# A change to a kernel

A Trainium2 kernel in raw Bass. Each change is traced through the code before it is run; then its result is given, and at the end why.

## The inputs

From the reference program:

~~~python
D_MODEL = 1024
BATCH = 1
SEQ = 512
DEPTH = 2
DEC_BATCH = 8
DEC_SEQ = 4
PAST_LEN = 1024
PAGE_SIZE = 128
N_MIXERS = 2
N_SSM_LAYERS = (DEPTH + 1) // 2
N_ATTN_LAYERS = DEPTH // 2
SSM_GROUP = 16
SSM_GROUPS = D_MODEL // SSM_GROUP
SSM_STATE = 64
SWA_GROUPS = ((128, 1), (512, 4), (2048, 16))
N_SWA_GROUPS = len(SWA_GROUPS)
SWA_HEADS = 8
SWA_HEAD_DIM = 64
SWA_WIDTH = SWA_HEADS * SWA_HEAD_DIM
Q_BLOCK = 128
N_MEM = 256
MEM_HEADS = 4
MEM_HEAD_DIM = D_MODEL // MEM_HEADS
D_FF = -(-8 * D_MODEL // (3 * 256)) * 256
RMS_EPS = 1e-6
LOG_STEP_MIN = math.log(1e-3)
LOG_STEP_MAX = math.log(1e-1)
kernel_name = 'hybrid_s5_dilated_swa_memxattn_step'
~~~

The reference program's inputs, by name, type and shape:

~~~text
x_prompt: float32 [1, 512, 1024]
x_sample: float32 [8, 4, 1024]
mem_prompt: float32 [1, 256, 1024]
state_ssm_re: float32 [1, 8, 64, 64]
state_ssm_im: float32 [1, 8, 64, 64]
cache_swa0_k: float32 [1, 8, 128, 8, 64]
cache_swa0_v: float32 [1, 8, 128, 8, 64]
cache_swa1_k: float32 [1, 8, 512, 8, 64]
cache_swa1_v: float32 [1, 8, 512, 8, 64]
cache_swa2_k: float32 [1, 8, 1024, 8, 64]
cache_swa2_v: float32 [1, 8, 1024, 8, 64]
cache_mem_k: float32 [2, 8, 256, 4, 256]
cache_mem_v: float32 [2, 8, 256, 4, 256]
norm_mix_g: float32 [2, 1024]
norm_mem_g: float32 [2, 1024]
norm_memin_g: float32 [2, 1024]
norm_ffn_g: float32 [2, 1024]
ssm_lambda_re: float32 [1, 64, 64]
ssm_lambda_im: float32 [1, 64, 64]
ssm_b_re: float32 [1, 64, 64, 16]
ssm_b_im: float32 [1, 64, 64, 16]
ssm_c_re: float32 [1, 64, 16, 64]
ssm_c_im: float32 [1, 64, 16, 64]
ssm_d: float32 [1, 1024]
ssm_log_step: float32 [1, 64]
ssm_w_glu: float32 [1, 1024, 1024]
ssm_b_glu: float32 [1, 1024]
attn_w_qkv: float32 [1, 1024, 4608]
attn_q_norm_g: float32 [1, 3, 64]
attn_k_norm_g: float32 [1, 3, 64]
attn_w_o: float32 [1, 512, 1024]
mem_w_q: float32 [2, 1024, 1024]
mem_w_kv: float32 [2, 1024, 2048]
mem_q_norm_g: float32 [2, 256]
mem_k_norm_g: float32 [2, 256]
mem_w_o: float32 [2, 1024, 1024]
ffn_w_in: float32 [2, 1024, 5632]
ffn_w_out: float32 [2, 2816, 1024]
~~~

## The kernel

This version passes the check below. Parts that the changes do not touch are left out, as marked.

~~~python
from contextlib import ExitStack
import numpy as np
import concourse.bass as bass
from concourse import mybir
F32 = mybir.dt.float32
F32R = mybir.dt.float32r
I32 = mybir.dt.int32
ALU = mybir.AluOpType
ACT = mybir.ActivationFunctionType
AX = mybir.AxisListType.X
P = 128
D = 1024
KT = D // P
SEQ, DB, DS = 512, 8, 4
NS = DB * DS
T = SEQ + NS
HT = T // 2
NM, MH, MD = 256, 4, 256
# ... lines 19 to 25 left out
FT = FF // P
SH, SD, SW = 8, 64, 512
NG = 3
RUNIT = 256
EPS = 1e-6
BIG = -1e30
UW = 11 * RUNIT
def hybrid_step(nc, a, o):
    with ExitStack() as ctx:
        names = {}
        def S(name):
            if name not in names:
                names[name] = ctx.enter_context(nc.semaphore(name))
            return names[name]
        class Lane:
            def __init__(self, eng, own):
                self.e, self.own, self.n, self.last = eng, own, {}, None
            def did(self, ins, sem=None):
                sem = sem or self.own
                ins.then_inc(S(sem), 1)
                self.n[sem] = self.n.get(sem, 0) + 1
                self.last = (sem, self.n[sem])
            def settle(self):
                if self.last:
                    self.e.wait_ge(S(self.last[0]), self.last[1])
            def need(self, sem, value):
                self.e.wait_ge(S(sem), value)
# ... lines 53 to 56 left out
        def rounded(name, buf, n, first=0):
            return nc.alloc_sbuf_tensor_at(name, [P, n], F32R, offset=at[buf] + 4 * first)
        ps = ctx.enter_context(nc.psum_tensor("ps", [P, 8, 512], F32))
# ... lines 60 to 65 left out
        ring = sb("ring", 2 * UW)
        mKT0 = sb("mKT", 2 * KT * NM)
        mV0 = sb("mV", 2 * 2 * D)
# ... lines 69 to 71 left out
        AR = 26944
        arena = sb("arena", AR)
# ... lines 74 to 81 left out
        items, units = {}, {}
        held, uses, turn_of, newest = set(), [0] * 8, [0], [0]
        def item(*key):
# ... lines 85 to 88 left out
            items[key] = newest[0] = bank + 8 * uses[bank]
            uses[bank] += 1
        def hold(*key):
            item(*key)
            held.add(items[key] % 8)
        def release(*key):
            held.discard(items[key] % 8)
# ... lines 96 to 99 left out
        def unit(*key, slot=None):
            unit_at[0] += 1
            if slot is not None and unit_at[0] % 2 != slot:
                unit_at[0] += 1
            units[key] = unit_at[0]
# ... lines 105 to 110 left out
        def ends(n=None):
            m = newest[0]
            unit_end[unit_at[0]] = (f"bank_full{m % 8}", m // 8 + 1)
# ... lines 114 to 118 left out
        def fill(pe, key):
            n = items[key]
# ... lines 121 to 123 left out
        def filled(key, ins):
            ins.then_inc(S(f"bank_full{items[key] % 8}"), 1)
        def full(L, key):
            n = items[key]
            L.e.wait_ge(S(f"bank_full{n % 8}"), n // 8 + 1)
            return ps[:, n % 8, :]
        def free(L, key, ins):
            n = items[key]
            ins.then_inc(S(f"bank_free{n % 8}"), 1)
            L.last = (f"bank_free{n % 8}", n // 8 + 1)
        def landed(e, key):
            n = items[key]
            e.wait_ge(S(f"bank_free{n % 8}"), n // 8 + 1)
        def uslot(key, kt):
            n = units[key]
            return ring[:, (n % 2) * UW:(n % 2) * UW + kt * RUNIT].rearrange("p (k c) -> p k c", k=kt)
        def uready(pe, key):
            n = units[key]
            pe.wait_ge(S(f"w_full{n % 2}"), wcount(n))
        for i in range(2):
            item("par", i)
        for f in range(KT):
# ... lines 146 to 162 stand in the diff
        plan_memkv(0, 1)
        item("par", 2)
        for i in range(2):
            item("cT", i)
        for j in range(1, 4):
            plan_kv(0, j)
        plan_four("U", 0)
        plan_four("Q", 0)
        plan_kv(0, 4)
        plan_four("W", 0)
        plan_kv(0, 5, 0)
        plan_four("K", 0)
        for k in range(NB):
            if k in (0, 1):
                plan_kv(0, 6 + k, 0)
# ... lines 178 to 191 left out
        def plan_resid(name):
            for j in range(4):
                unit(name, j, 0, slot=0 if (name, j) == ("glu", 0) else None)
                for m in range(2):
# ... lines 196 to 203 stand in the diff
        def plan_keys(l, b):
            for i in range(4):
                item("skT", l, b, i)
            if b >= 1:
                item("ssT", l, b - 1)
        KEYS = (((0,), (1, 2), ()), ((3,), (4,), (5,)), ((6,), (7,), ()), ((), (), ()))
        def plan_memattn(l):
            for h in range(MH):
                unit("mq", l, h)
# ... lines 213 to 219 left out
                ends()
# ... lines 221 to 248 left out
            for j in range(4):
                unit(f"mo{l}", j, 0)
# ... lines 251 to 255 left out
                if j % 2:
                    ends()
        def plan_ffn(l):
            for u in range(FT):
                unit("fi", l, u)
# ... lines 261 to 263 left out
            for j in range(4):
                for s in range(2):
                    unit(f"fo{l}", j, s)
# ... lines 267 to 271 left out
        def plan_swa():
            for n in range(24):
                if n % 2 == 0:
                    unit("qkv", n // 2)
                item("qk", n, 0)
                item("qk", n, 1)
                if n % 2:
                    ends()
# ... lines 280 to 288 left out
            for u in range(12, 18):
                unit("qkv", u)
# ... lines 291 to 299 left out
                ends()
# ... lines 301 to 393 left out
        memT = hflat[:, 4 * T:4 * T + KT * NM].rearrange("p (f m) -> p f m", f=KT)
        mnat = mV0[:, 2 * D:].rearrange("p (c n) -> p c n", c=2)
        mk = sb("mk", KT * RUNIT)
# ... lines 397 to 404 left out
        def g_mem(l, f):
            return gcol[:, 16 + 8 * l + f:17 + 8 * l + f]
        def g_memin(l, f):
            return gcol[:, 32 + 8 * l + f:33 + 8 * l + f]
# ... lines 409 to 420 left out
        def load_unit(sp, src, key, kt, rows, cols):
            n = units[key]
            free_at = unit_before(n)
            if free_at:
                sp.wait_ge(S(free_at[0]), free_at[1])
            sp.dma_start(uslot(key, kt), src[rows, cols].rearrange("(k p) n -> p k n", p=P)) \
              .then_inc(S(f"w_full{n % 2}"), 16)
        def cols(j):
            return slice(j * RUNIT, (j + 1) * RUNIT)
# ... lines 430 to 693 left out
        def pool_qb(L, k, parts=range(2)):
# ... lines 695 to 744 left out
        def v_stats_x(L):
            L.need("rx_sums", 1)
            L.ts(rx, rx, 1.0 / D, EPS, ALU.mult, ALU.add, sem="rx_ms")
# ... lines 748 to 975 left out
        def pe_k(pe, k):
# ... lines 977 to 980 left out
            for i2 in range(2):
                b = [fill(pe, ("K", k, 2 * i2 + r)) for r in range(2)]
                for g in range(4):
                    gp = 4 * i2 + g
                    for j, ca in enumerate((CAr, CAi)):
# ... lines 986 to 991 left out
        def pe_y(pe, k, i2):
# ... lines 993 to 1013 left out
            for g in range(4):
                gp = 4 * i2 + g
                for j, ca in enumerate((CAr, CAi)):
# ... lines 1017 to 1057 left out
        def sp_final(sp):
# ... lines 1059 to 1062 left out
                  .then_inc(q, 16)
            landed(sp, ("fin", 1))
            for i in range(2):
                v = o[12 + i][0].rearrange("b (g r) p -> (b g) (r p)", r=2)
                for t in range(2):
# ... lines 1068 to 1079 stand in the diff
            L.ts(mss[:, 8:10], mss[:, 8:10], 1.0 / D, EPS, ALU.mult, ALU.add, sem="mss_ms")
            L.need("mss_sqrt", 1)
            L.recip(mss[:, 8:10], mss[:, 8:10])
            L.settle()
# ... lines 1084 to 1090 stand in the diff
                b = fill(pe, ("memT", l, f2))
                for q in range(4):
# ... lines 1093 to 1098 stand in the diff
                pe_kv(pe, l, j)
# ... lines 1100 to 1111 stand in the diff
                b = fill(pe, ("mkT", l, j - 1))
                for q in range(4):
                    ins = t.transpose(b[:, P * q:P * q + P], kout[:, q % 2, P * (q // 2):P * (q // 2) + P], ident[:])
                filled(("mkT", l, j - 1), ins)
        def a_value(L, l, jj):
            b = full(L, ("kv", l, 4 + jj))
            free(L, ("kv", l, 4 + jj), nc.scalar.activation(
                mV[:, l, :, 256 * jj:256 * jj + 256], b[:, :].rearrange("p (c n) -> p c n", c=2), ACT.Copy))
        def a_memkv(L, l, last=8):
# ... lines 1121 to 1134 stand in the diff
                    b = full(L, ("kv", l, j))
                    if 4 * l + j > 0:
                        L.need("mk_ready", 4 * l + j)
                    free(L, ("kv", l, j), s.activation(kraw.rearrange("p c n -> p (c n)"), b[:, :], ACT.Copy))
                    L.settle()
                    for c in range(2):
                        L.settle()
                        L.did(s.activation(scr[:], kraw[:, c], ACT.Square, accum_out=st[:, c:c + 1]))
                    L.settle()
                    L.did(s.activation(st[:, 2:4], st[:, 0:2], ACT.Sqrt, bias=epst[:], scale=1.0 / MD), "mk_sqrt")
# ... lines 1145 to 1154 left out
        def pool_key(L, j):
# ... lines 1156 to 1167 left out
            if j:
                L.need("mk_out", 16 * j)
# ... lines 1170 to 1172 left out
            for c in range(2):
                L.settle()
                L.did(g.tensor_scalar(kout[:, c], kraw[:, c], st[:, 4 + c:5 + c], None, ALU.mult))
            L.settle()
            L.did(g.tensor_tensor(kout, kout, mkg[:, 0:MD].unsqueeze(1).to_broadcast([P, 2, MD]), ALU.mult), "mk_ready")
# ... lines 1178 to 1183 stand in the diff
                if j == 0:
                    landed(L.e, ("mkT", 0, 3))
                L.settle()
                for c in range(2):
                    L.did(v.scalar_tensor_tensor(out=kout[:, c], in0=kraw[:, c], scalar=st[:, 4 + c:5 + c],
                                                 in1=mkg[:, MD * l:MD * l + MD], op0=ALU.mult, op1=ALU.mult),
                          "mk_ready" if c else None)
                b = full(L, ("mkT", l, j))
                free(L, ("mkT", l, j), v.tensor_copy(mKT[:, l, 2 * j:2 * j + 2].rearrange("p f m -> p (f m)"), b[:, :]))
        def load_resid(sp, w, name, nu, kt):
            for j in range(4):
                for s in range(nu):
                    load_unit(sp, w, (name, j, s), kt, slice(P * kt * s, P * kt * (s + 1)), cols(j))
        def pe_resid(pe, name, kt, src):
            for j in range(4):
                uready(pe, (name, j, 0))
                w = uslot((name, j, 0), kt)
                for m in range(2):
                    keys = [(name, 2 * j + m, h) for h in range(2)]
                    b = [fill(pe, key) for key in keys]
                    for k in range(kt):
                        last = [nc.tensor.matmul(b[h][:, 0:HT], w[:, k, P * m:P * m + P], src[:, k, half(h)],
                                                 start=(k == 0), stop=(k == kt - 1)) for h in range(2)]
                    for key, ins in zip(keys, last):
                        filled(key, ins)
        def v_resid(L, name, k, after=None, gain=None, late=0):
            for m in range(KT):
# ... lines 1211 to 1216 left out
                if m >= 1:
                    v_sum_squares(L, k, m - 1)
                    if m - 1 >= late:
                        v_low(L, k, m - 1, m - 1 - late, gain)
            v_sum_squares(L, k, KT - 1)
            v_low(L, k, KT - 1, KT - 1 - late, gain)
            for m in range(late):
                v_low(L, k, m, KT - late + m, gain)
        def h_home(k):
            return hhi if k in (0, 3) else hff
        def v_low(L, k, m, n, gain):
            L.need("h_hi", KT * (0, 1, None, 2, 3)[k] + n + 1)
            L.did(nc.vector.scalar_tensor_tensor(out=hlo[:, m], in0=xT[:, m], scalar=gain(m),
                                                 in1=h_home(k)[:, m].bitcast(F32), op0=ALU.mult, op1=ALU.subtract), "h_lo")
# ... lines 1231 to 1236 left out
        def a_square(L, name, k, m):
            if name == "glu":
                L.need("x_glu", 2 * m + 2)
            else:
                landed(L.e, (name, m, 0))
                landed(L.e, (name, m, 1))
            if m >= 2:
                L.need("ss_used", (KT - 1) * k + max(1, m - 2))
            L.did(nc.scalar.activation(squares(k, m), xT[:, m], ACT.Square), "sq_ready")
        def a_high(L, k, m, gain):
            L.did(nc.scalar.activation(h_home(k)[:, m], xT[:, m], ACT.Copy, scale=gain(m)), "h_hi")
        def a_tiles(L, name, k, gain, before=None, late=0):
            for m in range(KT):
                if before:
                    before(m)
                a_square(L, name, k, m)
                if name == "glu" and m == 0:
                    full(L, ("glu", KT - 1, 1))
                if m >= late:
                    a_high(L, k, m, gain)
            if late:
                full(L, (name, KT - 1, 1))
            for m in range(late):
                a_high(L, k, m, gain)
# ... lines 1261 to 1266 left out
        def a_norm(L, k):
            for h in range(2):
                b = full(L, ("ssq", k, h))
                free(L, ("ssq", k, h), nc.scalar.activation(rstd[:, half(h)], b[:, 0:HT], ACT.Sqrt, bias=epst[:],
                                                            scale=1.0 / D))
# ... lines 1272 to 1276 left out
        def v_floor(L, k):
            for h in range(2):
                b = full(L, ("ssq", k, h))
                free(L, ("ssq", k, h), nc.vector.tensor_scalar(rstd[:, half(h)], b[:, 0:HT], EPS / D, EPS * EPS,
                                                               ALU.mult, ALU.add))
        sgb = arena[:, 24592:24592 + 2 * T].rearrange("p (i t) -> p i t", i=2)
        yhi = rounded("y_hi_r", "arena", KT * T, 6400)[:].rearrange("p (k t) -> p k t", k=KT)
        ylo = rounded("y_lo_r", "arena", KT * T, 6400 + KT * T)[:].rearrange("p (k t) -> p k t", k=KT)
        glu_hi = [rounded(f"glu{i}_hi_r", "arena", KT * RUNIT, i * KT * RUNIT)[:].rearrange("p (k c) -> p k c", k=KT)
                  for i in range(2)]
        glu_ring = rounded("glu_lo_r", "ring", 2 * UW)
        def glu_lo(j):
            n = units[("glu", j, 0)] % 2
            return glu_ring[:, n * UW:n * UW + KT * RUNIT].rearrange("p (k c) -> p k c", k=KT)
        def a_gsplit(L, j):
            uready(L.e, ("glu", j, 0))
            if j == 1:
                full(L, ("U", NB - 1, 3))
            elif j >= 2:
                full(L, ("glu", 2 * j - 3, 1))
            L.did(nc.scalar.activation(glu_hi[j % 2], uslot(("glu", j, 0), KT), ACT.Copy), "g_hi")
        def v_gsplit(L, j):
            L.need("g_hi", j + 1)
            L.did(nc.vector.tensor_tensor(glu_lo(j), uslot(("glu", j, 0), KT), glu_hi[j % 2].bitcast(F32), ALU.subtract),
# ... lines 1301 to 1305 left out
        def v_ylow(L):
            for m in range(KT):
                L.need("y_hi", m + 1)
                L.did(nc.vector.tensor_tensor(ylo[:, m], hT[:, m], yhi[:, m].bitcast(F32), ALU.subtract), "y_lo")
        def pe_glu(pe):
            for j in range(4):
                pe.wait_ge(S("g_split"), j + 1)
                w = [glu_hi[j % 2], glu_lo(j)]
                for m in range(2):
                    keys = [("glu", 2 * j + m, h) for h in range(2)]
                    b = [fill(pe, key)[:, 0:HT] for key in keys]
                    for k in range(KT):
                        if (j, m) == (0, 0):
                            pe.wait_ge(S("y_lo"), k + 1)
                        last = mm3_halves(b, w, k, slice(P * m, P * m + P), yhi[:, k], ylo[:, k], k == 0, k == KT - 1)
                    for key, ins in zip(keys, last):
                        filled(key, ins)
        def a_glu(L):
            for m in range(KT):
                if m % 2 == 0 and m < 6:
                    a_gsplit(L, m // 2 + 1)
                for h in range(2):
                    b = full(L, ("glu", m, h))
                    n = 2 * m + h
# ... lines 1330 to 1335 stand in the diff
                    v_gsplit(L, m // 2 + 1)
                for h in range(2):
# ... lines 1338 to 1343 stand in the diff
        hhi = rounded("h_hi_r", "hT", KT * T)[:].rearrange("p (k t) -> p k t", k=KT)
        hlo = rounded("h_lo_r", "arena", KT * T)[:].rearrange("p (k t) -> p k t", k=KT)
        alo = rounded("act_lo_r", "arena", FT * T, ACT0)[:].rearrange("p (k t) -> p k t", k=FT)
        WS0 = ACT0 + FT * T
        WP = KT * RUNIT
        wsp = [rounded("w_parts0_r", "arena", 2 * WP, WS0)[:].rearrange("p (i n) -> p i n", i=2),
               rounded("w_parts1_r", "hT", 2 * WP)[:].rearrange("p (i n) -> p i n", i=2)]
        HF0 = WS0 + 2 * WP
        hff = rounded("h_ffn_r", "arena", KT * T, HF0)[:].rearrange("p (k t) -> p k t", k=KT)
        sqf = arena[:, HF0 + KT * T:HF0 + KT * T + 2 * T].rearrange("p (i t) -> p i t", i=2)
        sgf = sqf
        sq2 = arena[:, HF0 + KT * T + 2 * T:HF0 + KT * T + 4 * T].rearrange("p (i t) -> p i t", i=2)
        sqt = arena[:, 14976:14976 + 2 * T].rearrange("p (i t) -> p i t", i=2)
        rq = sqt[:, 0]
        MR = KT * NM // T
        def ahi(l, k):
            if k < 2 * MR:
                base = (mK_r, mV_r)[k // MR]
                o_ = KT * NM * l + T * (k % MR)
                return base[:, o_:o_ + T]
            return hlo[:, k - 2 * MR] if k < 2 * MR + KT else hff[:, k - 2 * MR - KT]
        def sp_ffn(sp, l):
            wv = a["ffn_w_in"][l].rearrange("(k p) (h n) -> p k h n", p=P, h=2)
            def put(u, n, i=None):
                lo = u * P if i is None else (2 * i + u) * P
                src = wv[:, :, :, lo:lo + P] if i is None else wv[:, :, :, bass.ts(2 * i + u, P)]
                for h in range(2):
                    sp.dma_start(ring[:, (n % 2) * UW:(n % 2) * UW + KT * RUNIT].rearrange(
                        "p (k h c) -> p k h c", k=KT, h=2)[:, :, h], src[:, :, h]).then_inc(S(f"w_full{n % 2}"), 8 * 2)
            for u in range(2):
                n = units[("fi", l, u)]
                sp.wait_ge(S(unit_end[n - 2][0]), unit_end[n - 2][1])
                put(u, n)
            with sp.Fori(1, FT // 2) as i:
                for u in range(2):
                    n = units[("fi", l, u)]
# ... lines 1380 to 1383 left out
        def w_raw(l, key):
            if len(key) == 1:
                return uslot(("fi", l, key[0]), KT)
            return uslot((f"fo{l}", key[0], key[1]), FT // 2)[:, :, P * key[2]:P * key[2] + P]
        def w_part(q, i, key):
            kt, c = (KT, RUNIT) if len(key) == 1 else (FT // 2, P)
            return wsp[q % 2][:, i, 0:kt * c].rearrange("p (k c) -> p k c", k=kt)
        def piece_used(e, l, key, i=0):
            if len(key) == 1:
                m = items[("fi", l, key[0], 3)]
            elif key[1] == 1:
                m = items[(f"fo{l}", 2 * key[0] + key[2], 1)]
# ... lines 1396 to 1398 left out
            e.wait_ge(S(f"bank_full{m % 8}"), i + (m // 8 + 1))
        out_pieces = [(j, s, m) for j in range(4) for s in range(2) for m in range(2)]
        def a_split(L, l, key, i=0, reuse=True):
            q = piece(l, key)
            if len(key) == 1:
                n = units[("fi", l, key[0])]
                L.e.wait_ge(S(f"w_full{n % 2}"), 32 * i + wcount(n))
                if reuse:
                    m = items[("fi", l, key[0], 3)]
                    L.e.wait_ge(S(f"bank_full{m % 8}"), i + m // 8)
            else:
                uready(L.e, (f"fo{l}", key[0], key[1]))
# ... lines 1411 to 1413 left out
        def v_split(L, l, key, i=0):
            q = piece(l, key)
            L.e.wait_ge(S(f"w_hi{q % 2}"), i + (q // 2 + 1))
            nc.vector.tensor_tensor(w_part(q, 1, key), w_raw(l, key), w_part(q, 0, key).bitcast(F32), ALU.subtract) \
              .then_inc(S(f"w_split{q % 2}"), 1)
        def mm3_halves(outs, w, k, cs, xhi, xlo, start, stop):
            t = nc.tensor
            for n, (wp, x) in enumerate(((w[0], xhi), (w[0], xlo), (w[1], xhi))):
                last = [t.matmul(outs[h], wp[:, k, cs], x[:, half(h)], start=start and n == 0, stop=stop and n == 2)
                        for h in range(2)]
            return last
        def pe_ffn(pe, l):
            def unit_step(u, i):
# ... lines 1427 to 1429 left out
                first = u == 0 and isinstance(i, int)
                for j in range(2):
                    pair = [items[("fi", l, u, 2 * j + h)] for h in range(2)]
                    for m in pair:
                        pe.wait_ge(S(f"bank_free{m % 8}"), i + m // 8)
                    for k in range(KT):
                        if first and j == 0:
                            pe.wait_ge(S("h_lo"), KT * (2 * l + 1) + k + 1)
                        last = mm3_halves([ps[:, m % 8, 0:HT] for m in pair], w, k, slice(P * j, P * j + P),
                                          hff[:, k], hlo[:, k], k == 0, k == KT - 1)
                    for m, ins in zip(pair, last):
                        ins.then_inc(S(f"bank_full{m % 8}"), 1)
                    if first and j == 0:
# ... lines 1443 to 1448 left out
            for j, s, mm in out_pieces:
# ... lines 1450 to 1453 left out
                b = [fill(pe, key) if s == 0 else ps[:, items[key] % 8, :] for key in keys]
                for k in range(FT // 2):
# ... lines 1456 to 1458 left out
                    last = mm3_halves([x[:, 0:HT] for x in b], w, k, slice(0, P), ahi(l, tile), alo[:, tile],
                                      s == 0 and k == 0, s == 1 and k == FT // 2 - 1)
                if s == 1:
                    for key, ins in zip(keys, last):
                        filled(key, ins)
                else:
                    last[1].then_inc(S("half_used"), 1)
        def a_ffn(L, l):
            last = FT // 2 - 1
# ... lines 1468 to 1502 left out
        def v_ffn(L, l):
            last = FT // 2 - 1
# ... lines 1505 to 1507 left out
            def unit_step(u, i, final=False):
# ... lines 1509 to 1518 left out
                for j in range(4):
                    m, h = items[("fi", l, u, j)], half(j % 2)
                    L.e.wait_ge(S(f"bank_full{m % 8}"), i + (m // 8 + 1))
# ... lines 1522 to 1577 left out
        ring_r = rounded("ring_r", "ring", 2 * UW)
# ... lines 1579 to 1592 left out
        def mw_used(e, l, n):
            m = items[("mq", l, n, 3) if n < MH else (f"mo{l}", 2 * (n - MH) + 1, 1)]
            e.wait_ge(S(f"bank_full{m % 8}"), m // 8 + 1)
        def a_wsplit(L, l, n):
            q = 2 * MH * l + n
            uready(L.e, ("mq", l, n) if n < MH else (f"mo{l}", n - MH, 0))
            if n % MH >= 2:
                mw_used(L.e, l, n - 2)
            elif n == MH:
                full(L, ("ssT", l, DB - 1))
            elif n > MH:
                full(L, ("so", l))
            nc.scalar.activation(mw_part(l, n, 0), mw_raw(l, n), ACT.Copy).then_inc(S(f"mw_hi{q % 2}"), 1)
# ... lines 1606 to 1626 left out
        def sp_cache(sp, l):
            for n in range(2 * DB):
                b = n % DB
                if n >= NCK:
                    if n - NCK < DB:
                        m = items[("skT", l, n - NCK, 3)]
                        sp.wait_ge(S(f"bank_full{m % 8}"), m // 8 + 1)
# ... lines 1634 to 1643 left out
                elif n < 2 and l == 1:
                    m = items[("sA", 1) if n == 0 else ("bo", 1)]
                    sp.wait_ge(S(f"bank_full{m % 8}"), m // 8 + 1)
                src = a["cache_mem_k" if n < DB else "cache_mem_v"][l, b].rearrange("(c p) h n -> p c (h n)", p=P)
                sp.dma_start(ck[:, n % NCK], src).then_inc(S(f"ck{n % NCK}"), 16)
        def pe_memattn(pe, l):
# ... lines 1650 to 1655 left out
            for h in range(MH):
                w = pe_wready(pe, l, h)
                for d in range(2):
# ... lines 1659 to 1664 left out
                    for n in range(KT):
# ... lines 1666 to 1668 left out
                        last = mm3_halves(b, w, k, slice(P * d, P * d + P), hhi[:, k], hlo[:, k], n == 0, n == KT - 1)
# ... lines 1670 to 1768 left out
            for j in range(4):
                w = pe_wready(pe, l, MH + j)
                for m in range(2):
                    keys = [(f"mo{l}", 2 * j + m, h) for h in range(2)]
                    b = [fill(pe, key)[:, 0:HT] for key in keys]
                    for k in range(KT):
                        last = mm3_halves(b, w, k, slice(P * m, P * m + P), xhi[:, k], hhi[:, k], k == 0, k == KT - 1)
# ... lines 1776 to 1928 left out
                    free(L, ("sp", l), v.tensor_copy(own(pz), b[:, 0:256].rearrange("p (r b t) -> p r b t", b=DB, t=DS)))
# ... lines 1930 to 1967 left out
        VS = 7 * SW
        slot = [arena[:, VS * i:VS * i + VS].rearrange("p (c n) -> p c n", c=7) for i in range(4)]
# ... lines 1970 to 2093 left out
        def pe_qkv(pe):
# ... lines 2095 to 2116 left out
            for n in range(24):
# ... lines 2118 to 2122 left out
                for k in range(KT):
                    if n == 0:
                        pe.wait_ge(S("s_lo"), k + 1)
                    last = mm3_halves(b, w, k, slice(P * d, P * d + P), hhi[:, k], slo[:, k], k == 0, k == KT - 1)
# ... lines 2127 to 2140 left out
            for u in range(12, 18):
# ... lines 2142 to 2155 left out
                for c in range(2):
                    for k in range(KT):
                        for m, (x, y) in enumerate(passes):
                            last = [t.matmul(b[i][:, 256 * c:256 * c + 256], x[:, k, tsl(2 * i + c)], y[:, k, :],
# ... lines 2160 to 2162 left out
        def a_qkv(L):
# ... lines 2164 to 2178 left out
            for n in range(24):
# ... lines 2180 to 2182 left out
                for h in range(2):
                    b = full(L, ("qk", n, h))
                    L.did(s.activation(sqq[:, n % 2, half(h)], b[:, 0:HT], ACT.Square), "qk_sq")
                    free(L, ("qk", n, h), s.activation(qk_home(n)[:, half(h)], b[:, 0:HT], ACT.Copy,
                                                       scale=(g_sq, g_sk)[kind](g)))
# ... lines 2188 to 2197 left out
            for u in range(12, 18):
# ... lines 2199 to 2209 left out
                for i in range(2):
                    b = full(L, ("qkv", u, i))
                    for c in range(2):
                        ins = s.activation(dst[:, 2 * i + c], b[:, 256 * c:256 * c + 256], ACT.Copy,
                                           scale=rx[:, 2 * i + c:2 * i + c + 1])
# ... lines 2215 to 2274 left out
        def a_first_h(L):
            full(L, ("fo0", KT - 1, 1))
            for m in range(KT):
# ... lines 2278 to 2280 left out
                L.did(nc.scalar.activation(residues(hhi[:, m, 0:SEQ]), by_residue(xT[:, m, 0:SEQ]), ACT.Copy,
                                           scale=g_mix(1, m)))
# ... lines 2283 to 2415 left out
        def swa_rows(sp, c, b, lo, hi, sem):
            if lo is not None:
                sp.dma_start(lo[:, 0:SW], a[f"cache_swa0_{c}"][0, b].rearrange("p h n -> p (h n)")).then_inc(sem, 16)
# ... lines 2419 to 2425 left out
        def sp_swacache(sp):
            for n in range(2 * DB):
# ... lines 2428 to 2436 left out
                elif n >= 12:
                    if n < 14:
                        sp.wait_ge(S("pv_half"), 1)
                    else:
                        m = items[("bo", 0)]
                        sp.wait_ge(S(f"bank_full{m % 8}"), m // 8 + 1)
                elif n >= 4:
                    m = items[("bkT", n - 4, 6)]
                    sp.wait_ge(S(f"bank_full{m % 8}"), m // 8 + 1)
                x = slot[n % 4].rearrange("p c n -> p (c n)")
                swa_rows(sp, "k" if n < DB else "v", b, x[:, 0:5 * SW], x[:, 5 * SW:], S(f"slot{n % 4}"))
        def slot_ready(e, n):
            e.wait_ge(S(f"slot{n % 4}"), 64 * (n // 4 + 1))
# ... lines 2450 to 2453 left out
        def scores_done(e, b):
            if b % 4 == 3:
                m = items[("sA", b // 4)]
                e.wait_ge(S(f"bank_full{m % 8}"), m // 8 + 1)
# ... lines 2458 to 2610 left out
        def a_sattn(L):
# ... lines 2612 to 2616 left out
            def weights(s):
                L.need("bnmx_ready", s + 1)
                L.did(s_.activation(sx[:, s], sx[:, s], ACT.Exp, bias=sa[:, 42 + s:43 + s], scale=SS,
# ... lines 2620 to 2639 left out
        yo = arena[:, 17000:17000 + 2 * D].rearrange("p (i n) -> p i n", i=2)
# ... lines 2641 to 2669 left out
        def a_ahead(L, l):
            def step(m):
                if m in (2, 4):
                    a_wsplit(L, l, MH + 1 + m // 2)
# ... lines 2674 to 2684 left out
        def _(sp):
            sp_params(sp)
            load_unit(sp, a["mem_w_kv"][0], ("kv", 0, 0), KT, slice(0, D), cols(0))
            sp_states(sp)
            load_unit(sp, a["mem_w_kv"][0], ("kv", 0, 1), KT, slice(0, D), cols(1))
            sp_x8(sp, 0)
            sp_r8(sp)
            for j in range(2, 6):
                load_unit(sp, a["mem_w_kv"][0], ("kv", 0, j), KT, slice(0, D), cols(j))
                if j < 6:
                    sp.wait_ge(S("mk_ready"), j - 1)
                    sp.dma_start(o[10][0, 0].rearrange("(c p) h n -> p c h n", p=P)[:, :, j - 2], kout) \
                      .then_inc(S("mk_out"), 16)
            for k in range(NB):
                if k + 1 < NB:
                    sp_x8(sp, k + 1)
                if k < 2:
                    load_unit(sp, a["mem_w_kv"][0], ("kv", 0, 6 + k), KT, slice(0, D), cols(6 + k))
                elif k == 2:
                    load_unit(sp, a["ssm_w_glu"][0], ("glu", 0, 0), KT, slice(0, D), cols(0))
                sp_toeplitz(sp, k)
            for i in range(2):
                landed(sp, ("yT", NB - 1, 1, i))
            load_unit(sp, a["ssm_w_glu"][0], ("glu", 1, 0), KT, slice(0, D), cols(1))
# ... lines 2709 to 2720 stand in the diff
                    load_resid(sp, a["attn_w_o"][0], "wo", 1, 4)
                for h in range(MH):
                    load_unit(sp, a["mem_w_q"][l], ("mq", l, h), KT, slice(0, D), cols(h))
                load_resid(sp, a["mem_w_o"][l], f"mo{l}", 1, KT)
# ... lines 2725 to 2729 left out
            sp.wait_ge(S("mk_out"), 16 * 8)
        @block.gpsimd
        def _(pool):
# ... lines 2733 to 2744 left out
            for l in range(2):
                for j in range(4, 8):
                    landed(pool, ("kv", l, j))
# ... lines 2748 to 2757 left out
        def _(sc):
# ... lines 2759 to 2770 left out
            for k in range(NB):
# ... lines 2772 to 2777 left out
                    a_taps(L, k + 1)
                a_yT(L, k)
                if k + 2 < NB:
                    a_norm8(L, k + 2)
# ... lines 2782 to 2790 stand in the diff
            a_ffn(L, 0)
            a_first_h(L)
            a_qkv(L)
            a_attn(L)
            a_sattn(L)
            a_tiles(L, "wo", 3, lambda m: g_mem(1, m), late=4)
            a_wsplit(L, 1, 0)
            a_memattn(L, 1)
            a_tiles(L, "mo1", 4, lambda m: g_ffn(1, m), a_ahead(L, 1))
# ... lines 2800 to 2803 left out
        def _(vv):
# ... lines 2805 to 2816 left out
            v_decay(L)
            v_rotations(L, 0, 6)
            for k in range(NB):
                v_turned(L, k)
                v_ca(L, k)
# ... lines 2822 to 2830 stand in the diff
            v_memattn(L, 0)
            v_resid(L, "mo0", 1, v_ahead(L, 0), lambda m: g_ffn(0, m))
            v_norm(L, 1)
            v_ffn(L, 0)
            v_first_h(L)
# ... lines 2836 to 2840 left out
            v_resid(L, "wo", 3, None, lambda m: g_mem(1, m), late=4)
# ... lines 2842 to 2848 left out
        def _(pe):
            pe.wait_ge(S("consts_ready"), 1)
            pe_setup(pe)
            pe_memkv(pe, 0, 1)
# ... lines 2853 to 2860 left out
            for k in range(NB):
# ... lines 2862 to 2865 left out
                pe_y(pe, k, 0)
                if k + 1 < NB:
                    pe_w(pe, k + 1)
                pe_y(pe, k, 1)
                if k + 1 < NB:
# ... lines 2871 to 2876 stand in the diff
            pe_ffn(pe, 0)
            pe_qkv(pe)
            pe_attn(pe)
            pe_sattn(pe)
            pe_resid(pe, "wo", 4, hT)
# ... lines 2882 to 2887 left out
def kernel(**inputs):
# ... lines 2889 to 2894 left out
    for name, value in inputs.items():
# ... lines 2896 to 2898 left out
    outs = [nc.dram_tensor(f"out_{i}_dram", shape, _mybir.dt.float32, kind="ExternalOutput").ap()
            for i, shape in enumerate(_OUTS)]
# ... lines 2901 to 2903 left out
~~~

## The check

Each version is built for the chip and then run in the instruction-level simulator with its race detector on. The run must end, and the outputs must be finite and agree with the reference within bounds. A version can fail by a data race, a semaphore race, a deadlock, NaN or inf, wrong values, a read of memory that it has not written, or a refusal by the build. The simulator fills memory that was never written with NaN and refuses most reads of bytes that still belong to an earlier tile.

## Change 1, to the kernel above

~~~diff
--- before.py
+++ after.py
@@ -146,17 +146,21 @@
             item("xT", f)
         for f in range(2):
             item("xsT", f)
+        ASIDE = (1, 2, 5, 6)
         def plan_kv(l, j, slot=None):
             item("kv", l, j)
-            unit("kv", l, j, slot=slot)
-            ends()
+            if l == 0 or j not in ASIDE:
+                unit("kv", l, j, slot=slot)
+                ends()
             if 1 <= j <= 4:
                 item("mkT", l, j - 1)
         def plan_memkv(l, last=8):
+            plan_turned_mem(l)
+            for j in range(last):
+                plan_kv(l, j)
+        def plan_turned_mem(l):
             for f in range(KT // 2):
                 item("memT", l, f)
-            for j in range(last):
-                plan_kv(l, j)
         def plan_four(name, k, r=range(4)):
             for i in r:
                 item(name, k, i)
@@ -196,8 +200,10 @@
                     for h in range(2):
                         item(name, 2 * j + m, h)
                 ends()
+        plan_turned_mem(1)
         plan_resid("glu")
-        plan_memkv(1)
+        for j in range(8):
+            plan_kv(1, j)
         def plan_norm(k):
             item("ssq", k, 0)
             item("ssq", k, 1)
@@ -1068,12 +1074,68 @@
                     sp.dma_start(v[P * t:P * t + P], tA[:, P * (2 + 2 * i + t):P * (3 + 2 * i + t)]).then_inc(q, 16)
             n_out[0] += 6
         n_out = [0]
-        memT1 = arena[:, 4352:4352 + KT * NM].rearrange("p (f m) -> p f m", f=KT)
+        memT1 = rounded("memT1_hi_r", "arena", KT * NM, 4352)[:].rearrange("p (f m) -> p f m", f=KT)
+        ring_r = rounded("kv_lo_r", "ring", 2 * UW)
+        mk_lo = rounded("memT1_lo_r", "mk", 2 * NM, 2 * MD + 1024)
+        def mem_low(f):
+            if f >= 6:
+                return mk_lo[:, NM * (f - 6):NM * (f - 6) + NM]
+            at0 = UW * (f // 3) + KT * RUNIT + NM * (f % 3)
+            return ring_r[:, at0:at0 + NM]
+        ASIDE0 = 16400
+        aside_r = rounded("kv_aside_r", "arena", 2 * KT * RUNIT, ASIDE0)
+        def kv_raw(j):
+            if j in ASIDE:
+                i = (j - 1) % 4
+                return arena[:, ASIDE0 + KT * RUNIT * i:ASIDE0 + KT * RUNIT * (i + 1)].rearrange("p (k c) -> p k c", k=KT)
+            return uslot(("kv", 1, j), KT)
+        def kv_low(j):
+            if j in ASIDE:
+                v = aside_r[:, KT * RUNIT * ((j - 1) % 4):KT * RUNIT * ((j - 1) % 4 + 1)]
+            else:
+                n = units[("kv", 1, j)] % 2
+                v = ring_r[:, n * UW:n * UW + KT * RUNIT]
+            return v.rearrange("p (k c) -> p k c", k=KT)
+        KV_HI = [rounded(f"kv_hi{i}_r", "arena", KT * RUNIT, first)[:].rearrange("p (k c) -> p k c", k=KT)
+                 for i, first in enumerate((0, KT * RUNIT, 6400, 6400 + KT * RUNIT))]
+        def kv_high(j):
+            return KV_HI[j if j < 2 else 2 + j % 2]
+        def load_aside(sp, j):
+            i = (j - 1) % 4
+            if j >= 4:
+                m = items[("kv", 1, j - 4)]
+                sp.wait_ge(S(f"bank_full{m % 8}"), m // 8 + 1)
+            sp.dma_start(kv_raw(j), a["mem_w_kv"][1][:, cols(j)].rearrange("(k p) n -> p k n", p=P)) \
+              .then_inc(S(f"aside{i}"), 16)
+        def a_kvsplit(L, j):
+            if j in ASIDE:
+                L.need(f"aside{(j - 1) % 4}", 16 * (1 + j // 4))
+            else:
+                uready(L.e, ("kv", 1, j))
+            full(L, ("glu", 5, 1) if j == 0 else ("glu", 7, 1) if j < 4 else ("kv", 1, j - 2))
+            L.did(nc.scalar.activation(kv_high(j), kv_raw(j), ACT.Copy), "kv_hi")
+        def v_kvsplit(L, j):
+            L.need("kv_hi", j + 1)
+            L.did(nc.vector.tensor_tensor(kv_low(j), kv_raw(j), kv_high(j).bitcast(F32), ALU.subtract), "kv_split")
+        def a_mem_high(L):
+            for f in range(KT):
+                b = full(L, ("memT", 1, f // 2))
+                L.did(nc.scalar.activation(memT1[:, f], b[:, 256 * (f % 2):256 * (f % 2) + 256], ACT.Copy,
+                                           scale=g_memin(1, f)), "mt_hi")
+        def v_mem_low(L):
+            for f in range(KT):
+                b = full(L, ("memT", 1, f // 2))
+                L.need("mt_hi", f + 1)
+                ins = nc.vector.scalar_tensor_tensor(out=mem_low(f), in0=b[:, 256 * (f % 2):256 * (f % 2) + 256],
+                                                     scalar=g_memin(1, f), in1=memT1[:, f].bitcast(F32),
+                                                     op0=ALU.mult, op1=ALU.subtract)
+                if f % 2:
+                    free(L, ("memT", 1, f // 2), ins)
+                else:
+                    L.did(ins)
         kraw = kk[:, 0:512].rearrange("p (c n) -> p c n", c=2)
         kout = kk[:, 512:1024].rearrange("p (c n) -> p c n", c=2)
         st = sb("st", 64)
-        def mT(l):
-            return (memT, memT1)[l]
         def v_mem_norm(L):
             L.need("mss_ready", 1)
             L.did(nc.vector.tensor_reduce(mss[:, 8:10], mss[:, 0:8].rearrange("p (c k) -> p c k", c=2), AX, ALU.add))
@@ -1084,7 +1146,7 @@
             for c in range(2):
                 L.did(nc.vector.tensor_scalar(mnat[:, c], mnat[:, c], mss[:, 8 + c:9 + c], None, ALU.mult),
                       "mnat_ready" if c else None)
-        def pe_memkv(pe, l, last=8):
+        def pe_turned_mem(pe, l):
             t = nc.tensor
             pe.wait_ge(S("mnat_ready"), 1)
             for f2 in range(KT // 2):
@@ -1093,6 +1155,9 @@
                     f, c = 2 * f2 + q // 2, q % 2
                     ins = t.transpose(b[:, P * q:P * q + P], mnat[:, c, P * f:P * f + P], ident[:])
                 filled(("memT", l, f2), ins)
+        def pe_memkv(pe, l, last=8):
+            if l == 0:
+                pe_turned_mem(pe, 0)
             for f2 in range(KT // 2):
                 landed(pe, ("memT", l, f2))
             for j in range(last):
@@ -1100,12 +1165,21 @@
         def pe_kv(pe, l, j):
             t = nc.tensor
             b = fill(pe, ("kv", l, j))
-            uready(pe, ("kv", l, j))
-            w = uslot(("kv", l, j), KT)
-            for c in range(2):
-                for k in range(KT):
-                    ins = t.matmul(b[:, 256 * c:256 * c + 256], mT(l)[:, k, P * c:P * c + P], w[:, k, :],
-                                   start=(k == 0), stop=(k == KT - 1))
+            if l == 0:
+                uready(pe, ("kv", l, j))
+                w = uslot(("kv", l, j), KT)
+                for c in range(2):
+                    for k in range(KT):
+                        ins = t.matmul(b[:, 256 * c:256 * c + 256], memT[:, k, P * c:P * c + P], w[:, k, :],
+                                       start=(k == 0), stop=(k == KT - 1))
+            else:
+                pe.wait_ge(S("kv_split"), j + 1)
+                for c in range(2):
+                    for k in range(KT):
+                        hi, lo = memT1[:, k, P * c:P * c + P], mem_low(k)[:, P * c:P * c + P]
+                        for i, (x, w) in enumerate(((hi, kv_high(j)), (hi, kv_low(j)), (lo, kv_high(j)))):
+                            ins = t.matmul(b[:, 256 * c:256 * c + 256], x, w[:, k, :],
+                                           start=(k == 0 and i == 0), stop=(k == KT - 1 and i == 2))
             filled(("kv", l, j), ins)
             if 1 <= j <= 4:
                 pe.wait_ge(S("mk_ready"), 4 * l + j)
@@ -1121,14 +1195,18 @@
             s = nc.scalar
             if l == 0:
                 landed(L.e, ("par", 0))
-            for f2 in range(KT // 2):
-                b = full(L, ("memT", l, f2))
-                L.did(s.activation(mT(l)[:, 2 * f2], b[:, 0:256], ACT.Copy, scale=g_memin(l, 2 * f2)))
-                free(L, ("memT", l, f2), s.activation(mT(l)[:, 2 * f2 + 1], b[:, 256:512], ACT.Copy,
-                                                      scale=g_memin(l, 2 * f2 + 1)))
+                for f2 in range(KT // 2):
+                    b = full(L, ("memT", 0, f2))
+                    L.did(s.activation(memT[:, 2 * f2], b[:, 0:256], ACT.Copy, scale=g_memin(0, 2 * f2)))
+                    free(L, ("memT", 0, f2), s.activation(memT[:, 2 * f2 + 1], b[:, 256:512], ACT.Copy,
+                                                          scale=g_memin(0, 2 * f2 + 1)))
             if l == 0:
                 a_root_x(L)
             for j in range(last):
+                if l == 1 and j < 7:
+                    a_kvsplit(L, j + 1)
+                if (l, j) == (1, 7):
+                    a_wsplit(L, 0, 0)
                 if l == 1 and j == 4:
                     a_tiles(L, "glu", 0, lambda m: g_mem(0, m))
                 if j < 4:
@@ -1178,6 +1256,7 @@
         def v_memkv(L, l):
             v = nc.vector
             for j in range(4):
+                v_kvsplit(L, j + 1)
                 L.need("mk_sqrt", 4 * l + j + 1)
                 L.did(v.reciprocal(st[:, 4:6], st[:, 2:4]))
                 L.need("mk_out", 16 * (4 * l + j))
@@ -1330,6 +1409,8 @@
                     if n >= 2:
                         L.need("x_glu", n - 1)
                     free(L, ("glu", m, h), nc.scalar.activation(sgb[:, h, 0:HT], b[:, 0:HT], ACT.Sigmoid, bias=b_glu(m)))
+                if m == 6:
+                    a_kvsplit(L, 0)
         def v_glu(L):
             for m in range(KT):
                 if m % 2 == 0 and m < 6:
@@ -1338,6 +1419,8 @@
                     landed(L.e, ("glu", m, h))
                     L.tt(sgb[:, h, 0:HT], sgb[:, h, 0:HT], hT[:, m, half(h)], ALU.mult, dep=False)
                     L.tt(xT[:, m, half(h)], xT[:, m, half(h)], sgb[:, h, 0:HT], ALU.add, sem="x_glu")
+                if m == 6:
+                    v_kvsplit(L, 0)
         ACT0 = KT * T
         act = arena[:, ACT0:ACT0 + FT * T].rearrange("p (k t) -> p k t", k=FT)
         mK_r, mV_r = rounded("mKT_r", "mKT", 2 * KT * NM), rounded("mV_r", "mV", 2 * 2 * D)
@@ -2709,12 +2792,16 @@
             sp_final(sp)
             for j in (2, 3):
                 load_unit(sp, a["ssm_w_glu"][0], ("glu", j, 0), KT, slice(0, D), cols(j))
-            for j in range(8):
+                load_aside(sp, j - 1)
+            for j in (0, 3):
                 load_unit(sp, a["mem_w_kv"][1], ("kv", 1, j), KT, slice(0, D), cols(j))
-                if 2 <= j < 6:
-                    sp.wait_ge(S("mk_ready"), 4 + j - 1)
-                    sp.dma_start(o[10][1, 0].rearrange("(c p) h n -> p c h n", p=P)[:, :, j - 2], kout) \
-                      .then_inc(S("mk_out"), 16)
+            for j in range(4):
+                if 4 + j in ASIDE:
+                    load_aside(sp, 4 + j)
+                else:
+                    load_unit(sp, a["mem_w_kv"][1], ("kv", 1, 4 + j), KT, slice(0, D), cols(4 + j))
+                sp.wait_ge(S("mk_ready"), 5 + j)
+                sp.dma_start(o[10][1, 0].rearrange("(c p) h n -> p c h n", p=P)[:, :, j], kout).then_inc(S("mk_out"), 16)
             for l in range(2):
                 if l == 1:
                     sp_qkv(sp)
@@ -2782,9 +2869,9 @@
                 elif k + 2 == NB:
                     a_gsplit(L, 0)
             a_yhigh(L)
+            a_mem_high(L)
             a_glu(L)
             a_memkv(L, 1)
-            a_wsplit(L, 0, 0)
             a_memattn(L, 0)
             a_tiles(L, "mo0", 1, lambda m: g_ffn(0, m), a_ahead(L, 0))
             a_norm(L, 1)
@@ -2822,9 +2909,12 @@
                 v_states(L, k)
             v_gsplit(L, 0)
             v_final(L)
+            v_mem_low(L)
             v_glu(L)
             v_memkv(L, 1)
             for m in range(KT):
+                if m in (0, 2, 4):
+                    v_kvsplit(L, 5 + m // 2)
                 v_sum_squares(L, 0, m)
                 v_low(L, 0, m, m, lambda m: g_mem(0, m))
             v_wsplit(L, 0, 0)
@@ -2871,6 +2961,7 @@
                     pe_k(pe, k + 1)
                 pe_yT(pe, k)
             pe_final(pe)
+            pe_turned_mem(pe, 1)
             pe_glu(pe)
             pe_memkv(pe, 1)
             pe_memattn(pe, 0)
~~~

### Trace

1. Hunks in order.
 - Plan: `ASIDE = (1, 2, 5, 6)`. Layer-1 kv units 1, 2, 5, 6 leave the weight ring. The `memT` items of layer 1 move before `glu`.
 - Buffers: `memT1` becomes F32R at arena 4352. New views: `mem_low` (ring tails and `mk`), `kv_aside_r` (arena 16400), `KV_HI` (arena 0, 2048, 6400, 8448). New semaphores: `aside0/1`, `kv_hi`, `kv_split`, `mt_hi`.
 - PE: `pe_turned_mem` is split out, and `pe_kv` for l=1 becomes three F32R passes gated by `kv_split`.
 - ACT: `a_mem_high` is new. `a_kvsplit(0)` goes in `a_glu` at m=6, `a_kvsplit(1..7)` go inside `a_memkv`, and `a_wsplit(0,0)` moves to j=7.
 - DVE: `v_mem_low` is new. `v_kvsplit(0)` goes in `v_glu`, 1 to 4 in `v_memkv`, and 5 to 7 in the m loop after it.
 - SP: the loads are reordered, with `load_aside` added.

2. Spaces. `KV_HI` covers 0..4096 and 6400..10496, and `memT1` covers 4352..6400. The aside pair covers 16400..20496, inside AR = 26944. The `mk` part is 1536 + 512 = 2048 = KT*RUNIT, so it fits. A ring slot is 2816 words; a unit fills 2048, leaving 768 = 3*256 for `mem_low`. Nothing runs out of bounds. `ring_r` is rebound later with the same type, size and base, so the closures reach the same bytes. What else lives at `mk` 1536 and arena 16400 in the SSM phase is in lines left out.

3. Does `KV_HI` overwrite live glu operands? Slot 0 lies on `glu_hi[0]`, last used by unit 2 (m=4,5), and `full(L, ("glu", 5, 1) if j == 0` covers it. Slots 1 to 3 wait `("glu", 7, 1)`, which ends every read of `glu_hi[1]` and `yhi`. For j=4..7, `("kv", j-2)` ends the last read of the same slot.

4. Aside counts. j=1 needs 16 on aside0 and j=5 needs 16*(1+1) = 32; j=2 and 6 do the same on aside1. The reload of j=5 waits for bank_full of kv 1, and j=6 waits for kv 2. The low part overwrites the raw weights in place after `L.need("kv_hi", j + 1)`, so ACT has already read them.

5. Operands of the new instructions. `v_mem_low` has one PSUM input, an SBUF scalar and an SBUF in1, which is legal on VectorE. The matmuls take F32R on both sides. In a kv bank the c=0 group is finished before the c=1 start, so clearing the bits costs nothing.

6. PSUM sharing in the new memT path. ACT reads columns 0:256 for f=0, increments `mt_hi`, then reads 256:512 of the same bank for f=1. DVE meanwhile reads f=0 after `mt_hi` 1. Nothing orders ACT's f=1 read against DVE's f=0 read, in one bank and the same quadrants. The Trainium skill's PSUM page says that two engines on one bank and quadrant collide even when both read. Whether the check's detector counts read against read is not shown. This stands as a possible B.

7. The kv pipeline, first trips. kv 0: `a_kvsplit(0)` makes kv_hi 1, `v_kvsplit(0)` makes kv_split 1, and PE runs. ACT j=0 does `a_kvsplit(1)`, then evacuates kv 0 and gives mk_sqrt 5. DVE j=0 does `v_kvsplit(1)`, then mk_ready 5. PE does kv 1, then mkT 0 on mk_ready 5. SP loads kv 4 after bank_full of kv 0, then waits mk_ready 5 and gives mk_out 80, which DVE j=1 needs. These close.

8. A middle trip. ACT j=3 does `a_kvsplit(4)`: kv 4 is loaded and kv 2 is full. DVE j=3 does `v_kvsplit(4)`, making kv_split 5, and needs mk_out 16*7 = 112. SP's third output follows `load_aside(6)`, which waits only for kv 2. PE runs kv 4, then mkT 3 on mk_ready 8. DVE leaves `v_memkv`.

9. The last stretch, ACT side. At j=4 the order is `a_kvsplit(L, 5)` (kv_hi 6), then the whole of `a_tiles(L, "glu", 0, ...)`, eight tiles. Only at j=5 comes `a_kvsplit(L, 6)` (kv_hi 7). Inside the tiles, `a_square` has `if m >= 2: L.need("ss_used", (KT - 1) * k + max(1, m - 2))`. With k=0 this asks for 1, 1, 2, 3, 4, 5 at m = 2..7.

10. The last stretch, DVE side. The loop has `if m in (0, 2, 4): v_kvsplit(L, 5 + m // 2)` before `v_sum_squares(L, 0, m)`. At m=0, `v_kvsplit(5)` needs kv_hi 6, which is there. Squares 0 and 1 are then summed. At m=2, `v_kvsplit(6)` does `L.need("kv_hi", 7)`, before `v_sum_squares(L, 0, 2)`.

11. Can ACT reach kv_hi 7 first? It must finish all eight tiles. The body of `v_sum_squares` is left out. The factor KT-1 = 7 per norm and the floor of 1 at m=2 and 3 fit one increment per add, the first at call m=1. After calls 0 and 1 `ss_used` is then 1. ACT passes m=2 and m=3 and stops at m=4, which needs 2, and that comes from call 2. If the increments began at call 0, the value would be 2 and ACT would stop at m=5, needing 3. Either way m=7 needs 5, which two calls cannot give.

12. So ACT waits on `ss_used` from DVE's call 2, while DVE waits ahead of that call for kv_hi 7, which ACT issues only after the tiles. The skill gives ScalarE and VectorE strict FIFO queues, so neither can skip ahead. PE cannot help: kv 6 needs kv_split 7. The earlier kernel had no `kv_hi` wait in this DVE loop.

13. Remaining place: `a_wsplit(0,0)` at j=7 now runs before kv 7 is evacuated. The placement of `mw_part` is in lines left out, and the point is not reached.

14. Weighing. The ACT and DVE cycle is met on every schedule, and rests only on `ss_used` coming from `v_sum_squares`. The shared memT bank comes earlier in time but matters only if read against read is counted. The forecast is a deadlock in the glu tiles, with ACT at tile 4 and DVE at m=2.

Verdict before the run: it deadlocks (chance of passing: 5 in 100).

### Result

The version failed with a data race.

~~~text
PsumBankConflict: PSUM bank conflict (core 0): DVE READ(ps) and the earlier Activation READ(ps) both use PSUM bank 1, partitions 0-31, and nothing orders them: the earlier instruction is Activation instruction #170 and engine DVE is only synchronized with Activation instructions through #169.
Prior Instruction I-1319 : ACT Activation wait:S[bank_full1]>=17 out=[dt.float32r@memT1_hi_r_49_set+256:[[2048, 128], [1, 256]]] in=[dt.float32@ps_set+768:[[4096, 128], [1, 256]], 0, dt.float32@gcol_set+41:[[96, 128], [1, 1]], 0] func=ActivationFunctionType.Copy  update:S[mt_hi]++1
Current Instruction I-3829 : DVE TensorScalarPtr wait:S[mt_hi]>=1 out=[dt.float32r@ring_r_71_set+2048:[[5632, 128], [1, 256]]] in=[dt.float32@ps_set+512:[[4096, 128], [1, 256]], dt.float32@gcol_set+40:[[96, 128], [1, 1]], dt.float32@memT1_hi_r_49_set:[[2048, 128], [1, 256]]] op0=AluOpType.mult reverse0=False op1=AluOpType.subtract reverse1=False apply_transpose=False is_tensor_scalar_addr=False is_scalar_tensor_tensor=True is_tensor_tensor_scan=False negate_second_output=False  update:S[dve_done]++1
~~~

## Trying a fix

Step 6 found this: ACT #170 (I-1319) reads columns 256:512 of bank 1, while DVE's I-3829 reads 0:256 after `mt_hi` 1, which covers only #169. DVE must wait for the bank's second count. The cycle of steps 9 to 12 is mended too, by splits inside `a_tiles`.

~~~diff
--- before.py
+++ after.py
@@ -1126,5 +1126,5 @@
             for f in range(KT):
                 b = full(L, ("memT", 1, f // 2))
-                L.need("mt_hi", f + 1)
+                L.need("mt_hi", 2 * (f // 2) + 2)
                 ins = nc.vector.scalar_tensor_tensor(out=mem_low(f), in0=b[:, 256 * (f % 2):256 * (f % 2) + 256],
                                                      scalar=g_memin(1, f), in1=memT1[:, f].bitcast(F32),
@@ -1204,10 +1204,11 @@
                 a_root_x(L)
             for j in range(last):
-                if l == 1 and j < 7:
+                if l == 1 and j < 5:
                     a_kvsplit(L, j + 1)
                 if (l, j) == (1, 7):
                     a_wsplit(L, 0, 0)
                 if l == 1 and j == 4:
-                    a_tiles(L, "glu", 0, lambda m: g_mem(0, m))
+                    a_tiles(L, "glu", 0, lambda m: g_mem(0, m),
+                            lambda m: a_kvsplit(L, 5 + m // 2) if m in (2, 4) else None)
                 if j < 4:
                     b = full(L, ("kv", l, j))
~~~

Waits of 2, 4, 6 and 8 put both ACT reads of a bank before DVE's; ACT waits for nothing from `v_mem_low`. Splits 6 and 7 now precede ACT tiles 2 and 4, needing only kv 4 and kv 5 full, which PE reaches after DVE's splits 4 and 5. The main risk is left-out placements: `mw_part` at j=7, the ring tails, `mk` and arena 16400. They keep a pass somewhat better than even. Chance of passing: 62 in 100.

The patched version passed the check.

The run confirms that the check accepts both hunks together. It was not run on a chip, and no run shows the cycle or tests its hunk alone. The waits cure the bank conflict and give up DVE's even-tile read beside ACT's odd-tile read. The forecast's "needing only kv 4 and kv 5 full" is false: `a_kvsplit` also waits for the weights, `aside1` at 32 for split 6 and `uready` for split 7.

## Why change 1 failed

The deciding rule is in the message and in the Trainium skill's PSUM page: two engines on one bank and quadrant conflict, reads against reads included.

Before the change ACT alone read the `memT` banks, both halves in its own order, and its second read freed the bank. DVE took no part.

The cycle that the conflict would have hidden has its own rule: in two in-order queues, no wait may stand ahead of the work that the other queue needs before it can meet that wait.

A run on a chip could go wrong too: the skill measured ScalarE-read with VectorE-read raising `PSUM_COLLISION`, with readers mostly getting wrong data when they overlap. Not run here.

The trace in hindsight. Step 6 found the exact pair but left it open with "Whether the check's detector counts read against read is not shown". The PSUM page states that reads against reads collide, a data race is on the check's list of failures, and the message shows that the detector counts such a pair of reads. Step 14 then put the deadlock first, although it had itself noted that the memT bank comes earlier in time; the conflict is unordered by the code, so it is met before the glu tiles.

The cycle of steps 9 to 12 is likely real in the failing version, resting on the left-out body of `v_sum_squares`. The run stopped before it, so it was never seen. The patched version does not have it: ACT issues splits 6 and 7 ahead of its tiles 2 and 4, at the same tiles where DVE asks for them. The placements that steps 2 and 13 left open raised nothing in the patched version's run.

To carry over. When a second engine is added as a reader of a PSUM bank that another engine reads in parts, check that every read by the one is ordered against every read by the other in the same bank and quadrant, in either direction. A wait for the part whose result is used leaves the other engine's later reads unordered; disjoint columns and read-only access do not help.
